# A change to a kernel

A Trainium2 kernel in raw Bass. Each change is traced through the code before it is run; then its result is given, and at the end why.

## The inputs

From the reference program:

~~~python
D_MODEL = 1024
BATCH = 1
SEQ = 512
DEPTH = 1
HG_HEADS = 8
HG_DK = 128
HG_DV = D_MODEL // HG_HEADS
HG_CHUNK = 64
RET_HEADS = 8
RET_DV = D_MODEL // RET_HEADS
RET_DK = RET_DV // 2
RET_CHUNK = 128
ROPE_BASE = 10000.0
EPS = 1e-6
HG_Q = HG_HEADS * HG_DK
HG_V = HG_HEADS * HG_DV
RET_Q = RET_HEADS * RET_DK
RET_V = RET_HEADS * RET_DV
SPLITS = [HG_Q, HG_Q, HG_V, HG_V, RET_Q, RET_Q, RET_V, RET_V, D_MODEL, D_MODEL]
D_IN = sum(SPLITS)
DEPTH_2 = 2
N_A_LAYERS = DEPTH_2 // 2
N_B_LAYERS = DEPTH_2 - N_A_LAYERS
CONV_WIDTH = 31
HEAD_DIM = 64
N_HEADS = D_MODEL // HEAD_DIM
N_KV_HEADS = N_HEADS // 4
GROUP = N_HEADS // N_KV_HEADS
WINDOW = 128
BLOCK = 128
N_BUCKETS = 32
MAX_DISTANCE = 128
D_FF = -(-8 * D_MODEL // (3 * 256)) * 256
NEG_INF = -1e30
_drawn_inputs = setup_inputs
def setup_inputs(seed=0):
    out = dict(first_inputs(seed))
    for name, value in second_inputs(seed + 1).items():
        if name != "x":
            out[name + "_2"] = value
    return out
def setup_inputs(seed=0):
    import zlib
    import numpy as np
    out = dict(_drawn_inputs(seed))
    spreads = {}
    factors = {'norm_g': 3.268,
     'b_ada': 3.12,
     'hg_lb_logits': 7.003,
     'hg_norm_g': 8.0,
     'ret_norm_g': 8.0,
     'conv_b_pw1_2': 3.627,
     'conv_ln_b_2': 3.868,
     'norm_kv_2': 4.274,
     'sinks_2': 8.0}
    for name, (base, spread) in spreads.items():
        noise = np.random.default_rng([zlib.crc32(name.encode()), seed]).standard_normal(out[name].shape)
        drawn = base * np.exp(spread * noise) if base else spread * noise
        out[name] = __import__('jax').numpy.asarray(drawn.astype(out[name].dtype))
    for name, factor in factors.items():
        out[name] = (out[name] * factor).astype(out[name].dtype)
    return out
~~~

## The kernel

This version passes the check below. Parts that the changes do not touch are left out, as marked.

~~~python
from contextlib import ExitStack
import numpy as np
import concourse.bass as bass
from concourse import mybir
F32 = mybir.dt.float32
F32R = mybir.dt.float32r
I32 = mybir.dt.int32
ACT = mybir.ActivationFunctionType
ALU = mybir.AluOpType
AX_X = mybir.AxisListType.X
P = 128
T = 512
D = 1024
KC = D // P
NT = T // P
SLOTS = 4
# ... lines 17 to 25 left out
FF_CHUNKS = 22
FF_PARTS = (8, 8, 6)
HALF = KC // 2
TH = T // 2
PAIRED = tuple(c + h * HALF for c in range(HALF) for h in range(2))
# ... lines 31 to 37 left out
DVE_CHUNKS = (0, 2, 3, 4)
# ... lines 39 to 49 left out
def tap_schedule():
    stop = {c: {SHARED_CHUNK: SHARED_AT, PART_CHUNK: PART_AT}.get(c, TAPS) for c in DVE_CHUNKS}
    done, bank, last, order, runs, n = {c: 0 for c in DVE_CHUNKS}, {}, {}, [], [], 0
# ... lines 53 to 74 left out
GROUP = P // FOLD
# ... lines 76 to 85 left out
    for layer in range(2):
        if layer == 1:
            sizes += [("kv", 4), ("q", KC), ("w_o", KC)]
        for part, n in enumerate(FF_PARTS):
            sizes += [(f"up{layer}{part}", 2 * n), (f"down{layer}{part}", KC)]
    at, starts = 0, {}
# ... lines 92 to 96 left out
START, QUADS = phase_starts()
# ... lines 98 to 111 left out
class Steps:
    def __init__(self, eng, sem):
        self.eng, self.sem = eng, sem
        self.base, self.local, self.i, self.per = 0, 0, None, 0
    def enter(self, i, per):
        self.base, self.local, self.i, self.per = self.base + self.local, 0, i, per
    def leave(self, trips):
        assert self.local == self.per, (self.local, self.per)
        self.base, self.local, self.i, self.per = self.base + trips * self.per, 0, None, 0
    def mark(self, ins):
        ins.then_inc(self.sem, 1)
        self.local += 1
        return self.local
    def wait(self, local=None):
        v = self.base + (self.local if local is None else local)
        self.eng.wait_ge(self.sem, v if self.i is None else self.i * self.per + v)
    def done(self, ins):
        self.mark(ins)
        self.wait()
def program(nc, weights, ada_in, c_in, xT, x_turned, vec_in, sinks_in, rel_in, ret_tab, lvl_in, eye_in, tri_in, hot_in, ident_in, taps_in,
            rel_scratch, glu_scratch, outT):
    ctx = ExitStack()
    with ctx:
        def sb(name, shape, dt=F32, where=ctx):
            return where.enter_context(nc.sbuf_tensor(name, shape, dt))
        def sem(name):
            return ctx.enter_context(nc.semaphore(name))
# ... lines 139 to 154 left out
        ones = ones_r[:].bitcast(F32)
# ... lines 156 to 160 left out
        sq = sb("sq", [P, 2, T])
        lnv = sb("lnv", [P, T])
        rstd = sb("rstd", [P, T])
        hbuf = sb("hbuf", [P, 4, T])
        sink = sb("sink", [P, AH])
        sink_neg = sb("sink_neg", [P, AH])
        first = ExitStack()
# ... lines 168 to 200 left out
        second = ExitStack()
# ... lines 202 to 207 left out
        res = sb("res", [P, KC, T], where=second)
# ... lines 209 to 214 left out
        early_mem = ExitStack()
        hot = sb("hot", [33, REACH + 1], where=early_mem)
        rel = sb("rel", [33, AH], where=early_mem)
        rel_rows = sb("rel_rows", [AH, REACH + 1], where=early_mem)
        early_mem.close()
        spread_part = sb("spread_part", [P, FOLD, SPREAD], where=conv_mem)
# ... lines 221 to 230 stand in the diff
        vtok = sb("vtok", [P, NT, KVH * HD], where=attn_mem)
        qT = sb("qT", [P, 2, T], where=attn_mem)
        scores = sb("scores", [P, 2, NT, BAND], where=attn_mem)
# ... lines 234 to 239 left out
        attn_mem.close()
# ... lines 241 to 244 left out
        gps = ctx.enter_context(nc.psum_tensor("gps", [P, SLOTS, T], F32))
        aps = ctx.enter_context(nc.psum_tensor("aps", [P, 4, T], F32))
# ... lines 247 to 251 left out
        evicted = [sem(f"evicted{j}") for j in range(SLOTS)]
# ... lines 253 to 267 left out
        made = sem("made")
# ... lines 269 to 273 left out
        sq_ready = sem("sq_ready")
        sq_used = sem("sq_used")
# ... lines 276 to 308 left out
        res_ready = sem("res_ready")
# ... lines 310 to 333 left out
        sum_made = sem("sum_made")
        sum_high = sem("sum_high")
        sum_low = sem("sum_low")
        diff_made = sem("diff_made")
        diff_high = sem("diff_high")
        diff_low = sem("diff_low")
        first_low = sem("first_low")
# ... lines 341 to 346 stand in the diff
        silu_ready = sem("silu_ready")
        ff_ready = sem("ff_ready")
        ff_hi = sem("ff_hi")
# ... lines 350 to 352 left out
        def vcol(name, c=0):
            return vec[:, VEC[name] + c:VEC[name] + c + 1]
# ... lines 355 to 367 left out
        def close(ap, level):
            return ap.rearrange("p (n e h) -> p n e h", e=2, h=(P >> level) // 2)
# ... lines 370 to 375 left out
        products = [hbuf[:, 0, :], hbuf[:, 1, :], hbuf[:, 2, :], sq[:, 0, :], sq[:, 1, :]]
# ... lines 377 to 379 left out
        RMS_MIX, RMS_FIRST, RMS_LN, RMS_FF0, RMS_ATTN, RMS_FF1, RMS_LAST = range(7)
        SUMS = {}
        USED = {}
        for n in range(7):
            SUMS[n] = SUMS.get(n - 1, 0) + (KC if n in (RMS_MIX, RMS_LN) else 1)
            USED[n] = USED.get(n - 1, 0) + (KC - 2 if n - 1 in (RMS_FIRST, RMS_FF0, RMS_ATTN, RMS_FF1) else 0)
# ... lines 386 to 393 stand in the diff
            a, b = w[:, 2 * s, :], w[:, 2 * s + 1, :]
            made = {} if sums is None else {f"sum{n}": sums[:, s, at, :] for at, n in enumerate((1, 2, 4))}
            return {"w11": a[:, 0:T], "w12": a[:, T:], "diff": b[:, 0:T], "w22": b[:, T:], **made}
        def ff_parts(layer):
            for part, n in enumerate(FF_PARTS):
                yield part, n, layer * FF_CHUNKS + sum(FF_PARTS[:part]), START[f"up{layer}{part}"], START[f"down{layer}{part}"]
# ... lines 400 to 470 left out
        def _(pool):
# ... lines 472 to 522 left out
            TT(total, conv[:, DVE_CHUNKS[0], :], conv[:, POOL_CHUNK, :], ALU.add).then_inc(conv_sum, 1)
# ... lines 524 to 531 left out
            def pair_low(I, f, s):
                raw, hi, lo = blocks_of(w_raw, s), blocks_of(w_hi, s, sum_hi), blocks_of(w_lo, s, sum_lo)
                pool.wait_ge(hi_ready[2 * s], I + 1)
                TT(lo["w11"], raw["w11"], hi["w11"].bitcast(F32), ALU.subtract).then_inc(first_low, 1)
                pool.wait_ge(raw_in[2 * s + 1], I * 16 + 16)
                pool.wait_ge(diff_low, f + 1)
                TT(diff[:], raw["w11"], raw["diff"], ALU.subtract).then_inc(diff_made, 1)
                TT(lo["w12"], raw["w12"], hi["w12"].bitcast(F32), ALU.subtract).then_inc(lo_ready[2 * s], 1)
                pool.wait_ge(diff_high, f + 1)
# ... lines 541 to 549 stand in the diff
            lows(START["pw2"] + 1, START["up00"])
            ffn(0)
            lows(START["kv"], START["up10"])
            ffn(1)
        @block.scalar
        def _(act):
            own = Steps(act, act_own)
            def w_high(I, j):
                act.wait_ge(raw_in[j], I * 16 + 16)
                act.wait_ge(tile_done[j], I + 1)
                nc.scalar.copy(w_hi[:, j, :], w_raw[:, j, :]).then_inc(hi_ready[j], 1)
            def ahead(I, j):
                if not isinstance(I, int) or I * SLOTS + j + 3 < QUADS * SLOTS:
                    w_high(I + (j + 3) // SLOTS, (j + 3) % SLOTS)
# ... lines 564 to 568 left out
            def rms_square(n, c, src):
                if c >= 2:
                    act.wait_ge(sum_done, SUMS[n] - KC + c - 1)
                nc.scalar.activation(sq[:, c % 2, :], src, ACT.Square).then_inc(sq_ready, 1)
            def rms_finish(n, out=rstd, bank=aps[:, 0, :]):
                act.wait_ge(sum_done, SUMS[n])
                own.done(nc.scalar.activation(lnv[:], bank, ACT.Ln, bias=eps_col[:], scale=1.0 / D))
                nc.scalar.activation(out[:], lnv[:], ACT.Exp, scale=-0.5).then_inc(rstd_ready, 1)
            def gain_high(dst, c, gain):
                nc.scalar.mul(dst[:, c, :], res[:, c, :], gain(c)).then_inc(xh_ready, 1)
# ... lines 579 to 605 left out
            with act.Fori(0, PAIRS) as p:
                def at(c):
                    return p * (PAIR_CHUNKS // SLOTS) + (START["pairs"] + c // SLOTS)
                def chunk(c):
                    ahead(at(c), c % SLOTS)
                    return full(at(c), c % SLOTS)
                def bank(u):
# ... lines 613 to 719 left out
            def residual(phase, n, gain=None, dst=None, double=None, first_ahead=0):
                tables()
                for c in range(KC):
# ... lines 723 to 729 left out
                    square = nc.scalar.activation(sq[:, c % 2, :], res[:, c, :], ACT.Square)
                    if double is not None:
                        square = nc.scalar.activation(hbuf[:, c % 2, :], res[:, c, :], ACT.Square, scale=double(c))
# ... lines 733 to 745 left out
            def tap_products(first, last):
                for i in range(max(first, 0), max(last, 0)):
                    c, k = POOL_TAPS[i]
                    src, w = glu[:, c, k:k + T], vcol("w_dw", c + k * KC)
# ... lines 750 to 758 left out
            for c in range(KC):
# ... lines 760 to 765 left out
                nc.scalar.activation(conv[:, c, :], conv[:, c, :], ACT.Sigmoid, bias=vcol("b_pw1", c + KC)).then_inc(sig_ready, 1)
                tap_products(4 * c + 8 - 2 * POOL_TAPS_FROM, 4 * c + 10 - 2 * POOL_TAPS_FROM)
            for j in range(SLOTS):
                act.wait_ge(evicted[j], START["pw2"] + 1)
# ... lines 770 to 779 left out
            nc.scalar.mul(small[:, 0, :], aps[:, 1, 0:P], -1.0 / D).then_inc(mean_small, 1)
# ... lines 781 to 786 left out
            nc.scalar.activation(small[:, 2, :], small[:, 1, :], ACT.Exp, scale=-0.5).then_inc(rstd_small, 1)
            for c in range(KC):
                act.wait_ge(h_ready, KC + c + 1)
                nc.scalar.activation(xa_hi[:, c, :], hbuf[:, c % 4, :], ACT.Silu, bias=vcol("ln_b", c)).then_inc(xh_ready, 1)
                nc.scalar.activation(conv[:, c, :], hbuf[:, c % 4, :], ACT.Silu, bias=vcol("ln_b", c)).then_inc(silu_done, 1)
            raw, high = [blocks_of(w_raw, s) for s in range(2)], [blocks_of(w_hi, s, sum_hi) for s in range(2)]
            def first_row_high(I, s):
                act.wait_ge(raw_in[2 * s], I * 16 + 16)
                act.wait_ge(tile_done[2 * s], I + 1)
                nc.scalar.copy(w_hi[:, 2 * s, :], w_raw[:, 2 * s, :]).then_inc(hi_ready[2 * s], 1)
            def last_block_high(I, s):
                act.wait_ge(raw_in[2 * s + 1], I * 16 + 16)
                act.wait_ge(tile_done[2 * s + 1], I + 1)
                nc.scalar.copy(high[s]["w22"], raw[s]["w22"]).then_inc(hi_ready[2 * s + 1], 1)
# ... lines 801 to 810 stand in the diff
                nc.scalar.copy(high[s]["diff"], diff[:]).then_inc(diff_high, 1)
            def pair_high(I, f, s, back=1):
                first_row_high(I, s)
                sums_high(I, f, s, back)
# ... lines 815 to 851 stand in the diff
                    act.wait_ge(evicted[s], I + 2)
                    nc.scalar.activation(sq[:, s, :], sq[:, s, :], ACT.Silu).then_inc(silu_ready, 1)
# ... lines 854 to 862 stand in the diff
                        I1, s1 = up + (k + 1) // 2, (k + 1) % 2
                        more = k + 1 < n
                        if more:
                            first_row_high(I1, s1)
                        else:
# ... lines 868 to 875 stand in the diff
                        if k > 0:
                            hidden_high(f - 1, k - 1, 1 - s)
                        copied(f, 3, hbuf[:, 2 * s + 1, 0:TH], UP_ROW[s])
                        if more:
                            last_block_high(I1, s1)
                            diff_to_high(I1, f + 1, s1)
                        else:
                            w_high(down, 1)
                        copied(f, 4, GATE_ROW[s][:, TH:], UP_ROW[s])
# ... lines 885 to 915 left out
            for t in range(NT):
                ins = nc.scalar.mul(vtok[:, t, :], gps[:, 2 + t // 2, (t % 2) * 2 * P:(t % 2 + 1) * 2 * P], r_col[:, 1, t:t + 1])
# ... lines 918 to 952 left out
        def _(dve):
            own = Steps(dve, dve_own)
            TT, TS, STT = nc.vector.tensor_tensor, nc.vector.tensor_scalar, nc.vector.scalar_tensor_tensor
# ... lines 956 to 1035 left out
            with dve.Fori(0, PAIRS) as p:
# ... lines 1037 to 1039 left out
                def chunk(c):
# ... lines 1041 to 1043 left out
                def bank(u):
# ... lines 1045 to 1139 left out
                def branch_column(e):
                    c = GATE_CHUNKS[e]
                    dve.wait_ge(raw_in[c % SLOTS], at(c) * 16 + 16)
                    own.done(nc.vector.tensor_tensor_reduce(
                        hbuf[:, 2:4, :].rearrange("p e t -> p (e t)"), w_raw[:, c % SLOTS, :], silu_c, op0=ALU.mult, op1=ALU.add,
                        scale=1.0, scalar=0.0, accum_out=gate_sum[:, e:e + 1]))
# ... lines 1146 to 1177 left out
                def mix(e):
                    out = mixed[:, bass.ds(p * 2 + e, 1), :].rearrange("p o (a n s) -> p o a n s", n=2, s=P)
                    a, b = (gates[:, 2 * r + e:2 * r + e + 1, :] for r in range(2))
                    TT(out[:, :, :, 0, :], *(g[:, :, 0:2 * P].rearrange("p o (a s) -> p o a s", a=2) for g in (a, b)), ALU.add)
                    back = [[T, 1], [P, 2], [-1, P]]
                    TT(out[:, :, :, 1, :], view(a, 3 * P - 1, back), view(b, 3 * P - 1, back), ALU.add).then_inc(mixed_ready, 1)
# ... lines 1184 to 1221 left out
            def residual(phase, n, scale=None, shift=None, build=None, double=False):
                def add_squares(m):
                    dve.wait_ge(sq_ready, KC * n + m + 1)
                    if m > 1:
                        dve.wait_ge(sq_used, USED[n] + m - 1)
                    ins = TT(lnv[:], sq[:, 0, :] if m == 1 else lnv[:], sq[:, m % 2, :], ALU.add)
                    if double:
                        total = hbuf[:, 2, :]
                        ins = TT(total, hbuf[:, 0, :] if m == 1 else total, hbuf[:, m % 2, :], ALU.add)
                    ins.then_inc(sq_used, 1)
# ... lines 1232 to 1236 left out
                for c in range(KC):
# ... lines 1238 to 1241 left out
                    if scale is not None:
                        ins = STT(res[:, c, :], b, scale(c), res[:, c, :], ALU.mult, ALU.add)
                    elif shift is not None:
                        ins = STT(res[:, c, :], b, shift(c), res[:, c, :], ALU.add, ALU.add)
                    else:
                        ins = TT(res[:, c, :], b, res[:, c, :], ALU.add)
# ... lines 1248 to 1265 left out
            def taps(plan):
                for c, k, b, last in plan:
                    src, w, bank = glu[:, c, k:k + T], vcol("w_dw", c + k * KC), aps[:, b, :]
# ... lines 1269 to 1274 left out
                    else:
# ... lines 1276 to 1278 left out
                        else:
                            STT(conv[:, c, :], src, w, bank, ALU.mult, ALU.add).then_inc(conv_done, 1)
            bank_of = {c: b for run in TAP_PLAN for c, _, b, _ in run}
            def halves_in(c):
                I, j = START["pw1"] + c // 2, 2 * (c % 2)
                TT(conv[:, c, :], full(I, j + 1), lnv[:], ALU.mult).then_inc(evicted[j + 1], 1)
                own.mark(TT(gps[:, j, :], full(I, j), lnv[:], ALU.mult))
                return I, j
            def gate(c, I, j, scaled_at):
                dve.wait_ge(sig_ready, c + 1)
                own.wait(scaled_at)
                STT(glu[:, c, PAD:PAD + T], gps[:, j, :], vcol("b_pw1", c), conv[:, c, :], ALU.add, ALU.mult).then_inc(evicted[j], 1)
# ... lines 1291 to 1302 left out
            TT(conv[:, PART_CHUNK, :], gps[:, 0, :], conv[:, PART_CHUNK, :], ALU.add).then_inc(part_added, 1)
            dve.wait_ge(mean_rows, 1)
            for c in range(KC):
                TT(by_tile(conv[:, c, :]), rows_of, by_tile(conv[:, c, :]), ALU.add).then_inc(center_done, 1)
# ... lines 1307 to 1310 left out
            x_build(conv, lambda c: vcol("ln_g", c), xa_hi, xa_lo)
            for c in range(KC // 2, KC):
                normed_residual(c)
# ... lines 1314 to 1386 stand in the diff
                def gate_and_up(f, I, s):
                    if f == layer * FF_CHUNKS:
                        dve.wait_ge(rstd_ready, norm + 1)
                    dve.wait_ge(tile_done[2 * s + 1], I + 2)
                    TT(sq[:, s, :], GATE_ROW[s], rstd[:], ALU.mult).then_inc(evicted[s], 1)
                    own.done(TT(UP_ROWS[s], UP_ROWS[s], halves(hbuf[:, 2 * s + 1, :]), ALU.add))
                    own.done(TT(UP_ROWS[s], UP_ROWS[s], halves(rstd[:]), ALU.mult))
                    dve.wait_ge(silu_ready, f + 1)
                    TT(UP_ROWS[s], UP_ROWS[s], halves(sq[:, s, :]), ALU.mult).then_inc(ff_ready, 1)
                def hidden_low(f, k, s):
                    dve.wait_ge(ff_hi, f + 1)
                    TT(halves(hidden_lo[:, k, :]), UP_ROWS[s], halves(hidden_hi[:, k, :]).bitcast(F32), ALU.subtract).then_inc(ff_lo, 1)
                    if s == 1:
                        for j in (2, 3):
                            dve.sem_inc(evicted[j], 1)
                for part, n, f0, up, down in ff_parts(layer):
                    for k in range(n):
# ... lines 1404 to 1409 stand in the diff
                        if k > 0:
                            hidden_low(f - 1, k - 1, 1 - s)
                        if k + 1 < n:
                            last_sum_low(f + 1, 1 - s)
                        if k + 2 < n:
                            two_sums(up + (k + 2) // 2, f + 2, s)
                    gate_and_up(f, I, s)
                    hidden_low(f, k, s)
                    if part < len(FF_PARTS) - 1:
                        f, I = f + 1, down + KC // SLOTS
                        for c in range(KC):
                            j = c % SLOTS
                            TT(res[:, c, :], full(down + c // SLOTS, j), res[:, c, :], ALU.add).then_inc(evicted[j], 1)
# ... lines 1423 to 1435 left out
            for j in range(2):
                TT(kT[:, j, :], full(START["kv"], j), rstd[:], ALU.mult).then_inc(evicted[j], 1)
            TS(sink_neg[:], sink[:], -1.0, None, ALU.mult)
            dve.wait_ge(bias_in, 16)
            def queries(c):
                STT(qT[:, c % 2, :], full(START["q"] + c // SLOTS, c % SLOTS), -HD ** -0.5, rstd[:], ALU.mult, ALU.mult)\
                    .then_inc(evicted[c % SLOTS], 1)
# ... lines 1443 to 1482 left out
        def _(pe):
# ... lines 1484 to 1538 left out
            def dense_tokens(I, j, x):
                ready(I, j)
                ready(I, j + 1)
                for t in range(NT):
                    tok = slice(t * P, (t + 1) * P)
                    out = gps[:, j + t // 2, 2 * (t % 2) * P:2 * (t % 2 + 1) * P]
# ... lines 1545 to 1547 left out
                        mm(out, x[0][:, k, tok], wh, start=k == 0, stop=False)
                        mm(out, x[1][:, k, tok], wh, start=False, stop=False)
                        last = mm(out, x[0][:, k, tok], wl, start=False, stop=k == KC - 1)
                last.then_inc(tile_done[j + 1], 1)
# ... lines 1552 to 1562 stand in the diff
                if columns:
                    for t in range(NT):
                        tok = slice(t * P, (t + 1) * P)
                        mm(aps[:, 2, t:t + 1], lnv[:, tok], ones[:, 0:1], start=True, stop=False)
                        last = mm(aps[:, 2, t:t + 1], sq[:, 1, tok], ones[:, 0:1], start=False, stop=True)
                last.then_inc(sum_done, 1)
# ... lines 1569 to 1571 left out
            pe.wait_ge(made, 1)
            for c in range(KC):
                sum_squares(RMS_MIX, c)
            def shift(c):
# ... lines 1576 to 1582 left out
            def opening(c, k0, k1):
                dense(START["pairs"], c, xa, operand=x_wait(X_MIX) if c == 0 else None, part=(k0, k1))
# ... lines 1585 to 1601 left out
            def pair(p):
# ... lines 1603 to 1606 left out
                def bank(u):
# ... lines 1608 to 1655 left out
                def attend(e, r):
# ... lines 1657 to 1669 left out
                    if r == 0:
# ... lines 1671 to 1673 left out
                        for j, (n0, n1) in enumerate(((0, 3), (3, 5), (5, 6))):
                            src = at_far[:, n0 * P:n1 * P]
                            if j == 1:
                                src = src.rearrange("p (x s) -> p x s", x=2)
                            last = mm(later(b, j + 1), values(j), src, start=False, stop=j == 2)
                    else:
                        for j in range(NT):
                            o, n = CAUSAL[j]
                            src = at_r[:, e, o:o + n]
                            if j == 2:
                                src = src.rearrange("p (x s) -> p x s", x=2)
# ... lines 1685 to 1733 left out
            def layer(phase, x, blocks=KC, operand=None, first=0):
# ... lines 1735 to 1756 left out
            def column_sums(out, src, first, last):
                for g in range(NT):
                    ins = mm(out[g * GROUP:(g + 1) * GROUP, 0:P], ones[:, 0:GROUP], src[:, g * P:(g + 1) * P], start=first, stop=last)
                return ins
            def to_rows(src):
                for g in range(NT):
                    rows = slice(g * GROUP, (g + 1) * GROUP)
                    ins = mm(aps[:, g, g * P:(g + 1) * P], fold[rows, :], src[rows, :], start=True, stop=True)
# ... lines 1765 to 1799 left out
            for c in range(KC):
                if c > 0:
                    keep_busy(1, P)
                pe.wait_ge(sq_ready, KC * RMS_LN + c + 1)
                column_sums(gps[:, 0, :], sq[:, c % 2, :], c == 0, c == KC - 1).then_inc(sum_done, 1)
# ... lines 1805 to 1807 left out
            keep_busy(6)
            dense_abreast(START["pw2"], xa, lambda k: pe.wait_ge(xh_ready, KC * X_PW2 + k + 1), x_wait(X_PW2))
            layer("pw2", xa, first=SLOTS)
# ... lines 1811 to 1823 stand in the diff
                        last = mm(out, lows[s][name][:, w], x[name][:, k, 0, :], start=False, stop=not start or k == HALF - 1, **more)
                    return last
                pe.wait_ge(ff_lo, f + 1)
                if s == 1:
# ... lines 1828 to 1833 stand in the diff
                last = product("diff", UP_SUM[s], start=True, k1=split)
                if lead is None:
                    last.then_inc(product_done, 1)
                pe.wait_ge(partial_copied, 4 * f + 1)
                pe.wait_ge(sum_low, 2 * f + 1)
                last = product("sum2", UP_ROW[s], k1=split)
                if lead is not None:
                    product("diff", UP_SUM[s], start=True, k0=split).then_inc(product_done, 1)
                    last = product("sum2", UP_ROW[s], k0=split)
                last.then_inc(product_done, 1)
                pe.wait_ge(lo_ready[2 * s], I + 2)
                product("w12", GATE_ROW[s][:, 0:TH]).then_inc(tile_done[2 * s], 1)
                pe.wait_ge(partial_copied, 4 * f + 3)
                product("sum1", UP_ROW[s]).then_inc(product_done, 1)
                pe.wait_ge(lo_ready[2 * s + 1], I + 2)
                product("w22", UP_SUM[s])
                pe.wait_ge(partial_copied, 4 * f + 4)
                pe.wait_ge(sum_low, 2 * f + 2)
                product("sum4", GATE_ROW[s][:, TH:]).then_inc(tile_done[2 * s + 1], 1)
            def ffn(layer_n, norm, x_mix, hidden):
# ... lines 1854 to 1862 stand in the diff
                        for s in range(2):
                            up_pair(i * 2 + (f0 + s), i + up, s, x_mix)
                    ready_k = lambda k: pe.wait_ge(ff_lo, f0 + k + 3)
                    if part < len(FF_PARTS) - 1:
                        with pe.Fori(0, KC // SLOTS) as i:
                            for j in range(SLOTS):
                                dense(i + down, j, hidden, n, ready_k if j == 0 else None)
                    else:
                        layer(f"down{layer_n}{part}", hidden, n, ready_k)
# ... lines 1872 to 1878 left out
            def band_scores(c):
                pe.wait_ge(evicted[c % SLOTS], START["q"] + c // SLOTS + 2)
# ... lines 1881 to 1891 left out
            def band_probs(c, e):
                pe.wait_ge(p_ready, 2 * c + e + 1)
                for x in range(2 * NT - 1):
                    n, half = (x + 1) // 2, (x + 1) % 2
# ... lines 1896 to 1952 left out
def chunk(w):
# ... lines 1954 to 1983 left out
    for layer in range(2):
# ... lines 1985 to 2052 left out
    columns = {
        "norm_g": a["norm_g"], "b_ada": a["b_ada"], "lb0": a["hg_lb_logits"][0], "lb1": a["hg_lb_logits"][1],
        "hg_norm_g": a["hg_norm_g"], "ret_norm_g": a["ret_norm_g"], "norm_mix": a["norm_mix_2"],
        "norm_ffn": a["norm_ffn_2"], "b_pw1": a["conv_b_pw1_2"], "w_dw": a["conv_w_dw_2"], "b_dw": a["conv_b_dw_2"],
        "ln_g": a["conv_ln_g_2"], "ln_b": a["conv_ln_b_2"], "b_pw2": a["conv_b_pw2_2"], "norm_kv": a["norm_kv_2"],
        "norm_final": a["norm_final_2"], "final_g": a["final_g"], "c": a["c"],
# ... lines 2059 to 2074 left out
    aps = {k: nc.dram_tensor(f"{k}_dram", v.shape, mybir.dt.from_np(v.dtype), kind="ExternalInput").ap()
           for k, v in arrays.items()}
# ... lines 2077 to 2082 left out
~~~

## The check

Each version is built for the chip and then run in the instruction-level simulator with its race detector on. The run must end, and the outputs must be finite and agree with the reference within bounds. A version can fail by a data race, a semaphore race, a deadlock, NaN or inf, wrong values, a read of memory that it has not written, or a refusal by the build. The simulator fills memory that was never written with NaN and refuses most reads of bytes that still belong to an earlier tile. The race detector takes semaphore waits and drains, with what follows from them, as order. Queue order serves between TensorE's matmuls and transposes, except in the row-tile case below; on another engine it does not order a compute instruction's write after an earlier compute instruction's read, whatever the distance. It also counts as data races, when nothing orders them, two engines on one PSUM bank and 32-partition quadrant, reads included; two matmuls from different row tiles of one tiling mode into one bank and quadrant; and two Pool instructions in which different Q7 cores both read or both write the same 16 partitions, the cores being counted from each operand's start partition. A wait on an engine's compute instruction covers its earlier compute instructions. Most reads of SBUF or PSUM bytes last written under another tensor's name are refused, padding included.

## Change 1, to the kernel above

~~~diff
--- before.py
+++ after.py
@@ -221,10 +221,14 @@
         conv_mem.close()
         mix_mem = ExitStack()
         x_blocks = sb("x_blocks", [P, 3, HALF, 2, TH], F32R, where=mix_mem)
-        sum_hi = sb("sum_hi", [P, 2, 3, T], F32R, where=mix_mem)
-        sum_lo = sb("sum_lo", [P, 2, 3, T], F32R, where=mix_mem)
+        sums = sb("sums", [P, 2, 2, 3, T], F32R, where=mix_mem)
+        sum_hi, sum_lo = sums[:, :, 0], sums[:, :, 1]
         diff = sb("diff", [P, T], where=mix_mem)
         mix_mem.close()
+        square_mem = ExitStack()
+        sb("below_squares", [P, 3 * HALF * 2 * TH + 2 * 3 * T], where=square_mem)
+        squares = sb("squares", [P, 6, T], where=square_mem)
+        square_mem.close()
         attn_mem = ExitStack()
         bias = sb("bias", [P, AH, BAND], where=attn_mem)
         kT = sb("kT", [P, 2, T], where=attn_mem)
@@ -341,6 +345,8 @@
         product_done = sem("product_done")
         partial_copied = sem("partial_copied")
         scaled = sem("scaled")
+        block_high = sem("block_high")
+        block_ready = sem("block_ready")
         mix_made = sem("mix_made")
         mix_high = sem("mix_high")
         mix_ready = sem("mix_ready")
@@ -386,8 +392,14 @@
         X_MIX, X_CONV_IN, X_PW2, X_KV, X_Q = range(5)
         UP_SUM, UP_ROW, GATE_ROW = ((aps[:, 2, 0:TH], gps[:, 2, 0:TH]), (aps[:, 3, 0:TH], gps[:, 3, 0:TH]), (gps[:, 0, :], gps[:, 1, :]))
         UP_ROWS = (aps[:, 2:4, 0:TH], gps[:, 2:4, 0:TH])
-        STAGED = aps[:, 0:2, :]
         NORM_BANK = gps[:, 1, :]
+        MIX_BANKS, BLOCK_BANKS = aps[:, 0:2, :], aps[:, 2:4, :]
+        MIX_T2, MIX_T3, MIX_T1, MIX_T4 = (MIX_BANKS[:, n // 2, n % 2 * TH:(n % 2 + 1) * TH] for n in range(4))
+        SQUARES = [sq[:, 0, :], sq[:, 1, :]] + [squares[:, n, :] for n in range(5)] + [hbuf[:, 0, :]]
+        def staged(f):
+            return gps[:, 0:2, :] if f % FF_CHUNKS == 0 else aps[:, 0:2, :]
+        def block_bank(c):
+            return hbuf[:, 2, :] if c == KC - 2 else BLOCK_BANKS[:, c % 2, :]
         def halves(ap):
             return ap.rearrange("p (a t) -> p a t", a=2)
         def blocks_of(w, s, sums=None):
@@ -541,9 +553,23 @@
                 TT(lo["diff"], diff[:], hi["diff"].bitcast(F32), ALU.subtract).then_inc(diff_low, 1)
                 pool.wait_ge(hi_ready[2 * s + 1], I + 1)
                 TT(lo["w22"], raw["w22"], hi["w22"].bitcast(F32), ALU.subtract).then_inc(lo_ready[2 * s + 1], 1)
+            def add_squares(n, first, last):
+                for m in range(first, last):
+                    pool.wait_ge(sq_ready, KC * n + m + 1)
+                    if m > 1:
+                        pool.wait_ge(sq_used, USED[n] + m - 1)
+                    TT(lnv[:], SQUARES[0] if m == 1 else lnv[:], SQUARES[m], ALU.add).then_inc(sq_used, 1)
             def ffn(layer):
                 for part, n, f0, up, down in ff_parts(layer):
-                    with pool.Fori(0, n // 2) as i:
+                    first = 0
+                    if part == 0:
+                        norm = RMS_FF1 if layer else RMS_FF0
+                        add_squares(norm, 1, 5)
+                        pair_low(up, f0, 0)
+                        add_squares(norm, 5, KC - 1)
+                        pair_low(up, f0 + 1, 1)
+                        first = 1
+                    with pool.Fori(first, n // 2) as i:
                         for s in range(2):
                             pair_low(i + up, i * 2 + (f0 + s), s)
                     lows(down, down + KC // SLOTS)
@@ -801,10 +827,10 @@
             def sums_high(I, f, s, back=1):
                 act.wait_ge(tile_done[2 * s + 1], I + 2 - back)
                 act.wait_ge(sum_made, 3 * f + 2)
-                nc.scalar.copy(sum_hi[:, s, 0:2, :], STAGED).then_inc(sum_high, 1)
+                nc.scalar.copy(sum_hi[:, s, 0:2, :], staged(f)).then_inc(sum_high, 1)
             def last_sum_high(f, s):
                 act.wait_ge(sum_made, 3 * f + 3)
-                nc.scalar.copy(high[s]["sum4"], STAGED[:, 0, :]).then_inc(sum_high, 1)
+                nc.scalar.copy(high[s]["sum4"], staged(f)[:, 0, :]).then_inc(sum_high, 1)
             def diff_to_high(I, f, s):
                 act.wait_ge(diff_made, f + 1)
                 act.wait_ge(tile_done[2 * s + 1], I + 1)
@@ -815,37 +841,81 @@
                 last_block_high(I, s)
                 diff_to_high(I, f, s)
                 last_sum_high(f, s)
+            def copied(f, step, dst, src):
+                act.wait_ge(product_done, 4 * f + step)
+                nc.scalar.copy(dst, src).then_inc(partial_copied, 1)
             def residual_mix(layer, phase, n, x_mix, first_ahead=0):
-                gain = lambda c: vcol("norm_ffn", layer * KC + c)
-                up = START[f"up{layer}0"]
-                f0 = layer * FF_CHUNKS
-                def mix_to_high(m):
+                gain = lambda c: vcol("norm_ffn", layer * KC + PAIRED[c])
+                up, f0 = START[f"up{layer}0"], layer * FF_CHUNKS
+                def scale(c):
+                    m = c // 2
+                    act.wait_ge(evicted[c % SLOTS], START[phase] + c // SLOTS + 2)
+                    if c % 2 == 0 and m > 0:
+                        act.wait_ge(mix_made, HALF * layer + m)
+                    if c % 2 == 1 and m > 0:
+                        act.wait_ge(block_ready, KC * layer + 2 * m)
+                    nc.scalar.mul(block_bank(c), res[:, PAIRED[c], :], gain(c)).then_inc(scaled, 1)
+                def top_high(m):
+                    nc.scalar.mul(x_blocks[:, 0, m, 0, :], res[:, PAIRED[2 * m], 0:TH], gain(2 * m)).then_inc(block_high, 1)
+                def bottom_high(m):
+                    nc.scalar.mul(x_blocks[:, 1:3, m, 0, :], halves(res[:, PAIRED[2 * m + 1], :]), gain(2 * m + 1)).then_inc(block_high, 1)
+                def blocks_high(m):
+                    scale(2 * m)
+                    top_high(m)
+                    scale(2 * m + 1)
+                    bottom_high(m)
+                def mixes_high(m):
                     act.wait_ge(mix_made, HALF * layer + m + 1)
-                    nc.scalar.copy(x_mix[:, :, m, 0, :], hbuf[:, 2:4, :].rearrange("p a (b t) -> p (a b) t", t=TH)).then_inc(mix_high, 1)
+                    nc.scalar.copy(x_mix[:, :, m, 0, :], MIX_BANKS.rearrange("p a (b t) -> p (a b) t", t=TH)).then_inc(mix_high, 1)
+                def square(c):
+                    nc.scalar.activation(SQUARES[c], res[:, PAIRED[c], :], ACT.Square).then_inc(sq_ready, 1)
+                def ahead_of(c):
+                    if c >= first_ahead:
+                        ahead(START[phase] + c // SLOTS, c % SLOTS)
                 tables()
-                for c in range(KC):
-                    m, half, chunk = c // 2, c % 2, PAIRED[c]
-                    if first_ahead <= c < KC - 3:
-                        ahead(START[phase] + c // SLOTS, c % SLOTS)
-                    if half == 0 and m > 0:
-                        mix_to_high(m - 1)
-                    if c == KC - 2:
-                        first_row_high(up, 0)
-                        sums_high(up, f0, 0)
-                    if c == KC - 1:
-                        last_block_high(up, 0)
-                        diff_to_high(up, f0, 0)
-                        last_sum_high(f0, 0)
-                    act.wait_ge(evicted[c % SLOTS], START[phase] + c // SLOTS + 2)
-                    nc.scalar.mul(hbuf[:, half, :], res[:, chunk, :], gain(chunk)).then_inc(scaled, 1)
-                    if half == 0:
-                        nc.scalar.mul(x_blocks[:, 0, m, 0, :], res[:, chunk, 0:TH], gain(chunk)).then_inc(mix_high, 1)
-                    else:
-                        nc.scalar.mul(x_blocks[:, 1:3, m, 0, :], halves(res[:, chunk, :]), gain(chunk)).then_inc(mix_high, 1)
-                    if c >= 2:
-                        act.wait_ge(sq_used, USED[n] + max(1, c - 2))
-                    nc.scalar.activation(sq[:, c % 2, :], res[:, chunk, :], ACT.Square).then_inc(sq_ready, 1)
-                mix_to_high(HALF - 1)
+                ahead_of(0)
+                ahead_of(1)
+                scale(0)
+                top_high(0)
+                ahead_of(2)
+                scale(1)
+                bottom_high(0)
+                ahead_of(3)
+                square(0)
+                mixes_high(0)
+                scale(2)
+                top_high(1)
+                ahead_of(4)
+                square(1)
+                scale(3)
+                bottom_high(1)
+                square(2)
+                mixes_high(1)
+                square(3)
+                scale(4)
+                top_high(2)
+                first_row_high(up, 0)
+                square(4)
+                scale(5)
+                bottom_high(2)
+                mixes_high(2)
+                sums_high(up, f0, 0)
+                last_block_high(up, 0)
+                diff_to_high(up, f0, 0)
+                square(5)
+                scale(6)
+                top_high(3)
+                last_sum_high(f0, 0)
+                square(6)
+                act.wait_ge(evicted[3], START[phase] + 3)
+                bottom_high(3)
+                act.wait_ge(evicted[0], up + 1)
+                act.wait_ge(sum_low, 2 * f0 + 2)
+                copied(f0, 1, GATE_ROW[0][:, 0:TH], UP_ROW[0])
+                act.wait_ge(mix_made, HALF * layer + HALF)
+                for n in range(2):
+                    nc.scalar.copy(x_mix[:, 2 * n:2 * n + 2, HALF - 1, 0, :], halves(MIX_BANKS[:, n, :])).then_inc(mix_high, 1)
+                square(7)
             residual_mix(0, "pw2", RMS_FF0, xb_mix, first_ahead=1)
             def ffn(layer, hidden, norm, n_next, gain=None, dst=None):
                 def silu(f, I, s):
@@ -854,9 +924,6 @@
                 def hidden_high(f, k, s):
                     act.wait_ge(ff_ready, f + 1)
                     nc.scalar.copy(halves(hidden[:, k, :]), UP_ROWS[s]).then_inc(ff_hi, 1)
-                def copied(f, step, dst, src):
-                    act.wait_ge(product_done, 4 * f + step)
-                    nc.scalar.copy(dst, src).then_inc(partial_copied, 1)
                 for part, n, f0, up, down in ff_parts(layer):
                     for k in range(n):
                         f, I, s = f0 + k, up + k // 2, k % 2
@@ -868,8 +935,11 @@
                             w_high(down, 0)
                         if k > 0:
                             silu(f - 1, up + (k - 1) // 2, 1 - s)
-                        act.wait_ge(evicted[s], I + 1)
-                        copied(f, 1, GATE_ROW[s][:, 0:TH], UP_ROW[s])
+                        if part == 0 and k == 0:
+                            act.wait_ge(sq_used, USED[norm] + 4)
+                        else:
+                            act.wait_ge(evicted[s], I + 1)
+                            copied(f, 1, GATE_ROW[s][:, 0:TH], UP_ROW[s])
                         if more:
                             sums_high(I1, f + 1, s1)
                         copied(f, 2, hbuf[:, 2 * s + 1, TH:], UP_SUM[s])
@@ -1314,73 +1384,108 @@
             raw = [blocks_of(w_raw, s) for s in range(2)]
             last_low = [blocks_of(w_lo, s, sum_lo)["sum4"] for s in range(2)]
             last_high = [blocks_of(w_hi, s, sum_hi)["sum4"] for s in range(2)]
-            first_sum, second_sum = STAGED[:, 0, :], STAGED[:, 1, :]
+            first_sum, second_sum = (lambda f: staged(f)[:, 0, :]), (lambda f: staged(f)[:, 1, :])
             def two_sums(I, f, s):
                 for j in (2 * s + 1, 2 * s):
                     dve.wait_ge(raw_in[j], I * 16 + 16)
                 if f > 0:
                     dve.wait_ge(sum_low, 2 * f)
-                TT(first_sum, raw[s]["diff"], raw[s]["w22"], ALU.add).then_inc(sum_made, 1)
+                TT(first_sum(f), raw[s]["diff"], raw[s]["w22"], ALU.add).then_inc(sum_made, 1)
                 dve.wait_ge(sum_made, 3 * f + 1)
-                TT(second_sum, first_sum, raw[s]["w11"], ALU.subtract).then_inc(sum_made, 1)
+                TT(second_sum(f), first_sum(f), raw[s]["w11"], ALU.subtract).then_inc(sum_made, 1)
             def sums_low(f, s):
                 dve.wait_ge(sum_high, 2 * f + 1)
-                TT(sum_lo[:, s, 0:2, :], STAGED, sum_hi[:, s, 0:2, :].bitcast(F32), ALU.subtract).then_inc(sum_low, 1)
+                TT(sum_lo[:, s, 0:2, :], staged(f), sum_hi[:, s, 0:2, :].bitcast(F32), ALU.subtract).then_inc(sum_low, 1)
             def last_sum(f, s):
                 dve.wait_ge(sum_low, 2 * f + 1)
-                TT(first_sum, raw[s]["w12"], second_sum, ALU.subtract).then_inc(sum_made, 1)
+                TT(first_sum(f), raw[s]["w12"], second_sum(f), ALU.subtract).then_inc(sum_made, 1)
             def last_sum_low(f, s):
                 dve.wait_ge(sum_high, 2 * f + 2)
-                TT(last_low[s], first_sum, last_high[s].bitcast(F32), ALU.subtract).then_inc(sum_low, 1)
+                TT(last_low[s], first_sum(f), last_high[s].bitcast(F32), ALU.subtract).then_inc(sum_low, 1)
             def residual_mix(layer, phase, n, x_mix, shift=None):
-                up, f0, base = START[f"up{layer}0"], layer * FF_CHUNKS, 3 * HALF * layer
-                mixes = hbuf[:, 2:4, :].rearrange("p a (b t) -> p (a b) t", t=TH)
-                def add_squares(m):
-                    dve.wait_ge(sq_ready, KC * n + m + 1)
-                    if m > 1:
-                        dve.wait_ge(sq_used, USED[n] + m - 1)
-                    TT(lnv[:], sq[:, 0, :] if m == 1 else lnv[:], sq[:, m % 2, :], ALU.add).then_inc(sq_used, 1)
-                def mix(m):
-                    a, b = hbuf[:, 0, :], hbuf[:, 1, :]
-                    dve.wait_ge(scaled, KC * layer + 2 * m + 2)
-                    own.mark(TT(mixes[:, 0, :], a[:, TH:], a[:, 0:TH], ALU.subtract))
-                    at = own.local
-                    TT(mixes[:, 2, :], b[:, TH:], a[:, TH:], ALU.subtract)
-                    own.wait(at)
-                    own.done(TT(mixes[:, 1, :], b[:, TH:], mixes[:, 0, :], ALU.subtract))
-                    TT(mixes[:, 3, :], b[:, 0:TH], mixes[:, 1, :], ALU.subtract).then_inc(mix_made, 1)
-                def low(m, step, dst, src):
-                    dve.wait_ge(mix_high, base + 3 * m + step)
-                    TT(dst[:, :, m, 1, :], src, dst[:, :, m, 0, :].bitcast(F32), ALU.subtract).then_inc(mix_ready, 1)
-                def mix_low(m):
-                    dve.wait_ge(mix_made, HALF * layer + m + 1)
-                    low(m, 3, x_mix, mixes)
-                for c in range(KC):
-                    I, j, m, chunk = START[phase] + c // SLOTS, c % SLOTS, c // 2, PAIRED[c]
-                    if c % 2 == 0 and m > 0:
-                        mix_low(m - 1)
+                up, f0 = START[f"up{layer}0"], layer * FF_CHUNKS
+                gain = lambda c: vcol("norm_ffn", layer * KC + PAIRED[c])
+                second = lambda c: res[:, PAIRED[c], TH:]
+                first = lambda c: res[:, PAIRED[c], 0:TH]
+                made = {}
+                def evict(c):
+                    I, j, chunk = START[phase] + c // SLOTS, c % SLOTS, PAIRED[c]
                     b = full(I, j)
                     if shift is not None:
                         ins = STT(res[:, chunk, :], b, shift(chunk), res[:, chunk, :], ALU.add, ALU.add)
                     else:
                         ins = TT(res[:, chunk, :], b, res[:, chunk, :], ALU.add)
                     ins.then_inc(evicted[j], 1)
-                    if c % 2 == 0:
-                        if c >= 2:
-                            add_squares(c - 1)
-                        low(m, 1, x_blocks[:, 0:1], hbuf[:, 0:1, 0:TH])
-                        if c == 4:
-                            two_sums(up, f0, 0)
-                        if c == KC - 2:
-                            sums_low(f0, 0)
-                            last_sum(f0, 0)
+                def evicted_before(c):
+                    dve.wait_ge(evicted[c % SLOTS], START[phase] + c // SLOTS + 2)
+                def top_low(m):
+                    dve.wait_ge(block_high, KC * layer + 2 * m + 1)
+                    TT(x_blocks[:, 0, m, 1, :], block_bank(2 * m)[:, 0:TH], x_blocks[:, 0, m, 0, :].bitcast(F32), ALU.subtract).then_inc(block_ready, 1)
+                def bottom_low(m):
+                    c = 2 * m + 1
+                    dve.wait_ge(block_high, KC * layer + c + 1)
+                    high = x_blocks[:, 1:3, m, 0, :].bitcast(F32)
+                    if m < HALF - 1:
+                        ins = TT(x_blocks[:, 1:3, m, 1, :], halves(block_bank(c)), high, ALU.subtract)
                     else:
-                        mix(m)
-                        low(m, 2, x_blocks[:, 1:3], halves(hbuf[:, 1, :]))
-                        if c >= 3:
-                            add_squares(c - 1)
-                mix_low(HALF - 1)
+                        ins = STT(x_blocks[:, 1:3, m, 1, :], halves(res[:, PAIRED[c], :]), gain(c), high, ALU.mult, ALU.subtract)
+                    ins.then_inc(block_ready, 1)
+                def first_mix(m):
+                    c = 2 * m
+                    if m > 0:
+                        dve.wait_ge(mix_ready, (HALF + 1) * layer + m)
+                    dve.wait_ge(scaled, (KC - 1) * layer + c + 1)
+                    evicted_before(c)
+                    made[m] = own.mark(STT(MIX_T1, second(c), gain(c), block_bank(c)[:, 0:TH], ALU.mult, ALU.subtract))
+                def mix(m):
+                    c = 2 * m + 1
+                    evicted_before(c)
+                    own.wait(made[m])
+                    at = own.mark(STT(MIX_T2, second(c), gain(c), MIX_T1, ALU.mult, ALU.subtract))
+                    STT(MIX_T3, second(c), gain(c), block_bank(c - 1)[:, TH:], ALU.mult, ALU.subtract)
+                    own.wait(at)
+                    STT(MIX_T4, first(c), gain(c), MIX_T2, ALU.mult, ALU.subtract).then_inc(mix_made, 1)
+                def mix_low(m, first=0, last=HALF, step=1):
+                    dve.wait_ge(mix_high, (HALF + 1) * layer + m + step)
+                    mixes = MIX_BANKS.rearrange("p a (b t) -> p (a b) t", t=TH)[:, first:last]
+                    TT(x_mix[:, first:last, m, 1, :], mixes, x_mix[:, first:last, m, 0, :].bitcast(F32), ALU.subtract).then_inc(mix_ready, 1)
+                if shift is not None:
+                    dve.wait_ge(res_ready, KC)
+                evict(0)
+                evict(1)
+                top_low(0)
+                first_mix(0)
+                mix(0)
+                evict(2)
+                bottom_low(0)
+                mix_low(0)
+                top_low(1)
+                first_mix(1)
+                evict(3)
+                mix(1)
+                bottom_low(1)
+                mix_low(1)
+                evict(4)
+                top_low(2)
+                first_mix(2)
+                evict(5)
+                mix(2)
+                evicted_before(5)
+                two_sums(up, f0, 0)
+                bottom_low(2)
+                mix_low(2)
+                sums_low(f0, 0)
+                last_sum(f0, 0)
+                evict(6)
+                top_low(3)
+                first_mix(3)
                 last_sum_low(f0, 0)
+                evict(7)
+                mix(3)
+                bottom_low(3)
+                mix_low(3, 0, 2)
+                mix_low(3, 2, 4, 2)
+                dve.wait_ge(mix_ready, (HALF + 1) * (layer + 1))
                 two_sums(up, f0 + 1, 1)
             residual_mix(0, "pw2", RMS_FF0, xb_mix, shift=lambda c: vcol("b_pw2", c))
             def ffn(layer, hidden_hi, hidden_lo, norm, n_next, build=None):
@@ -1404,6 +1509,8 @@
                         f, I, s = f0 + k, up + k // 2, k % 2
                         if k > 0:
                             gate_and_up(f - 1, up + (k - 1) // 2, 1 - s)
+                        if part == 0 and k == 0:
+                            dve.wait_ge(sq_used, USED[norm] + KC - 2)
                         if k + 1 < n:
                             sums_low(f + 1, 1 - s)
                             last_sum(f + 1, 1 - s)
@@ -1552,11 +1659,11 @@
             def sum_squares(n, c):
                 pe.wait_ge(sq_ready, KC * n + c + 1)
                 mm(aps[:, 0, :], ones[:], sq[:, c % 2, :], start=c == 0, stop=c == KC - 1).then_inc(sum_done, 1)
-            def sum_running(n, double=False, columns=False, bank=aps[:, 0, :]):
+            def sum_running(n, double=False, columns=False, bank=aps[:, 0, :], last_square=sq[:, (KC - 1) % 2, :]):
                 pe.wait_ge(sq_used, USED[n] + KC - 2)
                 mm(bank, ones[:], lnv[:], start=True, stop=False)
                 pe.wait_ge(sq_ready, KC * n + KC)
-                last = mm(bank, ones[:], sq[:, 1, :], start=False, stop=True)
+                last = mm(bank, ones[:], last_square, start=False, stop=True)
                 if double:
                     mm(aps[:, 1, :], ones[:], hbuf[:, 2, :], start=True, stop=False)
                     last = mm(aps[:, 1, :], ones[:], hbuf[:, 1, :], start=False, stop=True)
@@ -1811,13 +1918,19 @@
             highs, lows = [blocks_of(w_hi, s, sum_hi) for s in range(2)], [blocks_of(w_lo, s, sum_lo) for s in range(2)]
             def up_pair(f, I, s, x_mix, lead=None):
                 x = {"w11": x_blocks[:, 0], "w12": x_blocks[:, 1], "sum4": x_blocks[:, 2],
-                     "sum1": x_mix[:, 0], "sum2": x_mix[:, 1], "diff": x_mix[:, 2], "w22": x_mix[:, 3]}
-                steps = {"w11": 1, "w12": 2, "sum4": 2}
+                     "sum2": x_mix[:, 0], "diff": x_mix[:, 1], "sum1": x_mix[:, 2], "w22": x_mix[:, 3]}
+                def input_made(name, k):
+                    if name == "w11":
+                        pe.wait_ge(block_ready, KC * lead + 2 * k + 1)
+                    elif name in ("w12", "sum4"):
+                        pe.wait_ge(block_ready, KC * lead + 2 * k + 2)
+                    else:
+                        pe.wait_ge(mix_ready, (HALF + 1) * lead + k + 1 + (k == HALF - 1 and name in ("sum1", "w22")))
                 def product(name, out, start=False, k0=0, k1=HALF):
                     more = {} if start else {"skip_group_check": True}
                     for k in range(k0, k1):
                         if lead is not None:
-                            pe.wait_ge(mix_ready, lead + 3 * k + steps.get(name, 3))
+                            input_made(name, k)
                         w = slice(k * P, (k + 1) * P)
                         mm(out, highs[s][name][:, w], x[name][:, k, 0, :], start=start and k == 0, stop=not start, **more)
                         mm(out, highs[s][name][:, w], x[name][:, k, 1, :], start=False, stop=not start, **more)
@@ -1828,6 +1941,8 @@
                     for j in (2, 3):
                         pe.wait_ge(evicted[j], I + 1)
                 pe.wait_ge(first_low, f + 1)
+                if lead is not None:
+                    pe.wait_ge(block_ready, KC * lead + KC - 2)
                 product("w11", UP_ROW[s], start=True).then_inc(product_done, 1)
                 pe.wait_ge(diff_low, f + 2)
                 split = HALF - 1 if lead is not None else HALF
@@ -1854,9 +1969,9 @@
                 for part, n, f0, up, down in ff_parts(layer_n):
                     first = 0
                     if part == 0:
-                        up_pair(f0, up, 0, x_mix, lead=3 * HALF * layer_n)
+                        up_pair(f0, up, 0, x_mix, lead=layer_n)
                         pe.wait_ge(evicted[1], up + 1)
-                        sum_running(norm, bank=NORM_BANK)
+                        sum_running(norm, bank=NORM_BANK, last_square=SQUARES[KC - 1])
                         up_pair(f0 + 1, up, 1, x_mix)
                         first = 1
                     with pe.Fori(first, n // 2) as i:
~~~

### Trace

1. Hunks in order.
 - Memory: `sum_hi`/`sum_lo` become views of `sums` [P,2,2,3,T]. `squares` [P,6,T] overlays part of it.
 - Semaphores `block_high` and `block_ready` are added.
 - Banks: `MIX_BANKS` = aps 0-1, `BLOCK_BANKS` = aps 2-3. `staged(f)` is gps 0-1 for f = 0 and 22, else aps 0-1. `block_bank(6)` is hbuf[2] and SQUARES[7] is hbuf[0].
 - Pool: takes the running square sum (lnv, `sq_used`) and peels the first two `pair_low`.
 - ACT: `residual_mix` is unrolled by hand, `copied(f0,1)` moves into it, and ffn k=0 waits on `sq_used`.
 - DVE: `residual_mix` is unrolled, with mixes in PSUM. ffn k=0 waits on `sq_used`.
 - PE: `last_square`, new input waits and reordered `x_mix` planes.

2. Memory. x_blocks is 3·4·2·256 = 6144 words and `sums` is 6144. `below_squares` is 6144+3072 = 9216, so `squares` is words 9216-12287, exactly `sums[:,1]`. That gives squares[0..2] = sum_hi[1,0..2] and squares[3..5] = sum_lo[1,0..2]. The stack peak (mix_mem has `diff` above) is unchanged.

3. Are squares overwritten before they are read? SQUARES[2..6] = squares[0..4].
 - ACT `sums_high(up,f0+1,1)` writes squares[0..1] = SQUARES[2,3], and `last_sum_high` writes squares[2] = SQUARES[4]. ACT first waits `sq_used >= USED[norm]+4`, and Pool's m=1..4 give exactly four increments. Closed.
 - DVE `sums_low(f0+1,1)` writes squares[3..4] = SQUARES[5,6], behind `USED[norm] + KC - 2`, six increments, m=1..6. Closed.
 - Name ownership: each plane of the s=1 sums is rewritten (two planes, then sum4, high and low) before PE's f0+1 product that reads it, by the `sum_low` waits.

4. The Pool chain. `lnv` is read back after `sq_used USED+m-1`, so each add follows its predecessor. This wait also covers different Q7 cores. All operands are SBUF: sq, squares, lnv. m runs 1..4, then 5..6; square 7 goes straight to PE as hbuf[0], after `sq_ready KC*n+8`. `sq_used` has DVE as incrementer for the neighbouring norms. Pool's first increment waits for a new `sq_ready`, downstream of the old sum. DVE's next increments follow its own wait for all six. No mixed increments.

5. Counts. `block_high`: top0, bottom0, ... bottom3 = 1..8. `top_low(m)` waits 2m+1 and `bottom_low(m)` 2m+2. `block_ready` gives the same eight. `scaled` has 7 per layer (0..6), matching `(KC-1)*layer + c + 1`. `mix_high` has three from `mixes_high` and two at the end = 5 = HALF+1. `mix_ready` also has five. PE waits 4 for k=3 of sum2/diff (planes 0,1) and 5 for sum1/w22 (planes 2,3). `mix_low(3,0,2)` fills planes 0,1, then `mix_low(3,2,4,2)` planes 2,3. They agree.

6. Values. Old planes were T1=a2-a1 (sum1), T2=b2-T1 (sum2), T3=b2-a2 (diff), T4=b1-T2 (w22). The new unpack places T2,T3,T1,T4 at planes 0..3, and the dictionary names sum2,diff,sum1,w22 for 0..3. The STT forms give second(c)·gain minus the same operands, and gain indexes PAIRED[c] like `res`. Same algebra. Each STT/TT has at most one PSUM tensor input, as the Trainium skill's page "PSUM — Partial Sum Buffer" requires: T2 reads res and T1; T3 reads res and the block bank; `second_sum` reads PSUM and raw.

7. Can ACT's `scale` overwrite a block bank still needed? scale(2), aps 2, waits `mix_made` 1, after T3 read block_bank(0) and after `top_low(0)`. scale(3), aps 3, waits `block_ready` 2 = `bottom_low(0)`. scale(4) waits mix_made 2 and scale(5) block_ready 4. scale(6) goes to hbuf[2]. ACT writing aps 2 while DVE reads aps 3 is two banks, which is allowed.

8. Mix banks. `first_mix(m)` waits `mix_ready` for m-1, which followed ACT's read through `mix_high`. In the final split ACT copies bank 0, then bank 1, while DVE `mix_low(3,0,2)` reads bank 0 after the first copy: different banks. DVE's second part waits for the second copy. `two_sums(up,f0+1,1)` then overwrites aps 0-1 after mix_ready 5. Closed.

9. Staging of f0 in gps 0-1. The last layer chunks in gps 0 and 1 are 4 and 5. DVE does `evicted_before(5)` before `two_sums`, and evict(4) is earlier on DVE. PE meanwhile writes only gps 2,3 (chunks 6,7). Next writers: ACT's `copied(f0,1)` into gps 0 waits `sum_low 2f0+2`, after the last staged read. PE's w12 waits `partial_copied`. NORM_BANK = gps 1 is written after `up_pair(f0)`, which waited sum_low 2f0+2; `last_sum`, the last reader of gps 1, precedes it. Written bits of gps 0 remain set by chunk 4's full-width matmul, so w12 adds to the copied value.

10. PE into aps 2-3. Before w11 (UP_ROW[0] = aps 3) it waits `block_ready` 6 = `bottom_low(2)`, the last reader of aps 3, after mix(2), the last reader of aps 2. The diff product (aps 2) comes later. ACT's copy from aps 3 in `copied(f0,1)` overlaps PE only in aps 2, since sum2 waits for partial_copied.

11. Deadlock walk.
 - Start: ACT scale(0), scale(1) need evict 0,1. DVE top_low(0) and first_mix(0) need block_high 1 and scaled 1. mix(0) releases mixes_high(0).
 - Middle: DVE evict(2), bottom_low(0), mix_low(0). ACT scale(2) frees first_mix(1), evict(3), then scale(3). mixes_high(1) needs mix(1), which needs only evict(3) and first_mix(1).
 - For m=2: scale(5) needs evict(5) and block_ready 4. mixes_high(2) needs mix(2). sums_high needs two_sums, which DVE issues before bottom_low(2). diff_to_high needs Pool, which needs squares 0..4 and first_row_high(up, 0), already issued.
 - End: evict(6) needs last_sum, which needs sums_high, issued before scale(6). last_sum_high precedes the evicted[3] wait, and evict(7) follows last_sum_low. `copied(f0,1)` needs w11, whose k=3 needs top_low(3), before evict(7). mix(3) needs no later ACT step.
 - Weight highs: ahead_of(0..4) covers indices 3..7, index 4 before any mixing. No cycle.

12. Is res read before it is written? ACT waits `evicted` in each scale, and evicted[3] START+3 before bottom_high(3) and square(7). DVE uses `evicted_before` in first_mix and mix, the last covering bottom_low(3). The added `res_ready, KC` wait has its increments in omitted lines. Whether it reaches 8 cannot be read there.

13. Reuse across phases. sq, hbuf[0], hbuf[2] and aps 2-3 are written after `evicted` of the current phase. That follows PE's operands and so the earlier readers that fed them. The attention tiles in omitted lines 234-239 and the conv layout may lie under `squares`. Before the change `sums_low` already wrote part of that range in the same phase, but the new writes start earlier. The deciding lines are left out, and no printed line shows a reader left there.

14. Weighing. No fault follows from the printed lines. The riskiest new access is `squares` over `sums[:,1]`, closed by `sq_used` +4 on ACT and +6 on DVE. The next is staging in gps 0-1, closed by `evicted_before(5)` and `sum_low, 2 * f0 + 2`. What remains is unseen: the owners under `squares` and the `res_ready` count. The forecast is a pass.

Verdict before the run: it passes the check (chance of passing: 80 in 100).

### Result

The version passed the check. It also gave the right result on a Trainium2 chip.

## Why change 1 passed

A near version failed with a data race:

~~~text
RaceCondition: Single-core race (core 0)
READ(res) without proper synchronization with prior op WRITE(res) which is DVE instruction #827, but this READ is only synchronized with DVE instructions through #826.
Prior Instruction I-4777 : DVE TensorScalarPtr out=[dt.float32@res_set+2048:[[4096, 128], [1, 512]]] in=[dt.float32@res_set+2048:[[4096, 128], [1, 512]], dt.float32@vec_set+412:[[424, 128], [1, 1]], dt.float32@rstd_set:[[512, 128], [1, 512]]] op0=AluOpType.mult reverse0=False op1=AluOpType.mult reverse1=False apply_transpose=False is_tensor_scalar_addr=False is_scalar_tensor_tensor=True is_tensor_tensor_scan=False negate_second_output=False  update:S[res_ready]++1
[cut]
~~~

From that version to this one:

~~~diff
--- before.py
+++ after.py
@@ -1450,4 +1450,6 @@
                     mixes = MIX_BANKS.rearrange("p a (b t) -> p (a b) t", t=TH)[:, first:last]
                     TT(x_mix[:, first:last, m, 1, :], mixes, x_mix[:, first:last, m, 0, :].bitcast(F32), ALU.subtract).then_inc(mix_ready, 1)
+                if shift is not None:
+                    dve.wait_ge(res_ready, KC)
                 evict(0)
                 evict(1)
@@ -1940,4 +1942,6 @@
                         pe.wait_ge(evicted[j], I + 1)
                 pe.wait_ge(first_low, f + 1)
+                if lead is not None:
+                    pe.wait_ge(block_ready, KC * lead + KC - 2)
                 product("w11", UP_ROW[s], start=True).then_inc(product_done, 1)
                 pe.wait_ge(diff_low, f + 2)
~~~

The place most likely to break is the start of the new DVE `residual_mix`: `evict(0)` and `evict(1)` now stand back to back. `evict(1)` reads `res[:, PAIRED[1], :]`, which is chunk 4. That chunk was last written by the first pass of `for c in range(KC // 2, KC): normed_residual(c)`.

The line that keeps it right is `dve.wait_ge(res_ready, KC)`. In the near version, without it, the message names a DVE write of `res` at `+2048`. With rows of 4096 elements that is 2048/512 = chunk 4. It increments `res_ready` as DVE #827, while the reader is ordered only through #826. The reader is cut off. The repair puts the wait on DVE just before `evict(0)` and `evict(1)`, and of these two only `evict(1)` reads chunk 4, so it is the likely reader.

The other added line, `pe.wait_ge(block_ready, KC * lead + KC - 2)`, does not bear on this message. It orders PE's w11 write to aps 3 after `bottom_low(2)`, the last reader of that bank, as step 10 says.

The deciding rule is in the message and on the Trainium skill's page "VectorE: DVE Perf Modes": the same engine's queue does not by itself make a read after a write safe, so the race detector wants a wait or an explicit drain between them.

The old code had a chain between the two evictions. After chunk 0, `low(m, 1, ...)` waited on `mix_high`, which ACT raised only after `act.wait_ge(evicted[...])`, and that covers earlier DVE instructions. The reordering moved `evict(1)` ahead of any such wait. Whether the near version would read stale data on the chip was not run.

The trace in hindsight. The forecast was right, but step 12 reached the deciding wait without its purpose. It treats `res_ready` only as a count in omitted lines and never asks whether DVE's back-to-back `evict(1)` is ordered after its own earlier write of chunk 4.

Step 11 is false in "ahead_of(0..4) covers indices 3..7": the printed call passes `first_ahead=1`, so `ahead_of(0)` does nothing and the indices are 4..7. Step 6 is loose in "second(c)·gain": `MIX_T4` is made from `first(c)`, as the algebra b1-T2 requires, and its conclusion stands.

The pass settles step 12's doubt that `res_ready` reaches 8 and step 13's doubt about owners under `squares`. Both rested on left-out lines.

To carry over. When a rewrite moves two VectorE instructions next to each other, check whether the waits that used to stand between them also ordered the second one's read after an earlier VectorE write.
